# A change to a kernel

A Trainium2 kernel in Tile. Each change is traced through the code before it is run; then its result is given, and at the end why.

## The inputs

From the reference program:

~~~python
D_MODEL = 1024
BATCH = 1
SEQ = 256
DEPTH = 1
CTX_LEN = 256
GRID_W = 64
D_MIX = D_MODEL
HEAD_DIM = 64
FT_GROUPS = 4
FT_GDIM = 64
FT_CH = FT_GROUPS * FT_GDIM
ATT_HQ = 8
ATT_HKV = 2
ATT_GROUP = ATT_HQ // ATT_HKV
ATT_CH = ATT_HQ * HEAD_DIM
DN_HEADS = 4
DN_DIM = 64
DN_CH = DN_HEADS * DN_DIM
CONV_K = 3
CONV_CH = 3 * DN_CH
CHUNK = 64
QBLK = 128
D_FF = 4 * D_MODEL
ROPE_THETA = 10000.0
AXIS_DIM = HEAD_DIM // 2
ROT_PAIRS = AXIS_DIM // 2
EPS = 1e-6
_S_F = FT_CH
_S_AQ = _S_F + ATT_CH
_S_AK = _S_AQ + ATT_HKV * HEAD_DIM
_S_AV = _S_AK + ATT_HKV * HEAD_DIM
_S_DQKV = _S_AV + CONV_CH
_S_DZ = _S_DQKV + DN_CH
PROJ = _S_DZ + 4 * DN_HEADS
SPLITS = (_S_F, _S_AQ, _S_AK, _S_AV, _S_DQKV, _S_DZ)
DEPTH_2 = 2
Q_BLOCK = 128
HEADS_FOX = 6
HEADS_SB = 5
HEADS_DSA = 5
IDX_HEADS = 8
IDX_DIM = 64
DSA_TOPK_MAX = 256
D_FF_2 = 4 * D_MODEL
PLE_DIM = 256
LN_EPS = 1e-5
N_BRANCH = 3
NEG = -1e30
DEEPNORM_ALPHA = (2 * DEPTH_2) ** 0.25
DEEPNORM_BETA = (8 * DEPTH_2) ** -0.25
def setup_inputs(seed=0):
    out = dict(first_inputs(seed))
    for name, value in second_inputs(seed + 1).items():
        if name != "x":
            out[name + "_2"] = value
    return out
def setup_inputs(seed=0):
    import zlib
    import numpy as np
    out = dict(_drawn_inputs(seed))
    spreads = {}
    factors = {'ctx': 3.174,
     'norm1_g': 8.0,
     'norm2_g': 5.445,
     'q_norm_g': 8.0,
     'k_norm_g': 8.0,
     'a_log': 3.106,
     'o_norm_g': 8.0,
     'b_forget_2': 5.035}
    for name, (base, spread) in spreads.items():
        noise = np.random.default_rng([zlib.crc32(name.encode()), seed]).standard_normal(out[name].shape)
        drawn = base * np.exp(spread * noise) if base else spread * noise
        out[name] = jnp.asarray(drawn.astype(out[name].dtype))
    for name, factor in factors.items():
        out[name] = (out[name] * factor).astype(out[name].dtype)
    return out
~~~

## The kernel

This version passes the check below. Parts that the changes do not touch are left out, as marked.

~~~python
from contextlib import ExitStack
import numpy as np
import concourse.bass as bass
import concourse.tile as tile
from concourse import mybir
F32 = mybir.dt.float32
F32R = mybir.dt.float32r
I32 = mybir.dt.int32
AF = mybir.ActivationFunctionType
OP = mybir.AluOpType
AX = mybir.AxisListType
# ... lines 12 to 24 stand in the diff
    f4 = np.float32
    out = {}
    t = np.arange(128)
    same = (t[:, None] // 64) == (t[None, :] // 64)
    out["ident"] = np.eye(128)
    out["m_le"] = same & (t[:, None] <= t[None, :])
# ... lines 31 to 104 left out
class K:
# ... lines 106 to 114 left out
        self.table, self.now, self.before = None, [], []
        self.minus = self.nc.vector
    def t(self, shape, tag, bufs=None, dt=F32, pool=None):
        self.n += 1
        bufs = bufs or BUFS[tag]
        pool = pool or (self.keep if tag in KEEP else self.rawp if tag in WEIGHT else self.act)
        size = bufs * 4 * int(np.prod(shape[1:]))
        self.sizes[tag] = max(self.sizes.get(tag, 0), size)
        return pool.tile(shape, dt, name=f"{tag}_{self.n}", tag=tag, bufs=bufs)
    def ps(self, shape, tag):
        self.n += 1
        return self.psp.tile(shape, F32, name=f"{tag}_{self.n}", tag=tag, bufs=PSB[tag])
    def pair(self, tag_h, tag_l, shape):
        return self.t(shape, tag_h, dt=F32R), self.t(shape, tag_l, dt=F32R)
# ... lines 129 to 131 left out
    def c(self, name, rows=128):
# ... lines 133 to 140 left out
    def actv(self, out, in_, func, **kw):
        i = self.nc.scalar.activation(out, in_, func, **kw).ins
        tab = TABLES.get(func)
# ... lines 144 to 162 left out
        for _ in range(3):
# ... lines 164 to 190 left out
        raw, = self.load(parts, 8, n)[0]
# ... lines 192 to 232 left out
        self.ident = self.c("ident")
# ... lines 234 to 237 left out
        with self.tc.tile_pool(name="b1", bufs=1) as self.act, self.tc.tile_pool(name="p1", bufs=1, space=P) as self.psp:
# ... lines 239 to 257 left out
    def gemv_piece(self, j, stage=(("raw", 4), ("raw", 4))):
        nc = self.nc
        p = self.ps([128, 512], "pw")
        nc.tensor.matmul(p[0:32, :], self.ident[0:12, j:j + 1].to_broadcast([12, 32]), self.bm, start=True, stop=False)
        for k, raw in self.modload(j, stage):
            g = k % 4
            nc.tensor.matmul(p[32 * g:32 * g + 32, :], self.sc[:, k, :], raw, start=(0 < k < 4), stop=(k >= 4))
        part = self.t([128, 512], "md")
        nc.scalar.copy(part, p)
        return part
    def block1(self):
        nc, A = self.nc, self.A
        crow = self.t([24, 128], "md")
        nc.sync.dma_start(crow[0:8, :], A["c"][0].rearrange("(a b) -> a b", b=128))
        nc.sync.dma_start(crow[8:16, :], A["c_ctx"].rearrange("(a b) -> a b", b=128))
        nc.sync.dma_start(crow[16:24, :], A["norm1_g"][0].rearrange("(a b) -> a b", b=128))
        pc = self.ps([128, 24], "pa")
        nc.tensor.transpose(pc, crow, self.ident[0:24, 0:24])
        self.sc = self.t([128, 8, 32], "sc")
        nc.vector.memset(self.sc, 0.0)
        self.actv(self.sc[:, :, 0:1], pc[:, 0:8, None], AF.Silu)
# ... lines 279 to 285 stand in the diff
            xt = self.t([128, 1024], "g4")
            src = A["ctx"] if tl < 2 else A["x"]
            nc.sync.dma_start(xt, src[0, (tl % 2) * 128:(tl % 2) * 128 + 128, :])
            sq = self.t([128, 1024], "g4")
            r = self.rmsrow(xt, sq)
            nc.vector.tensor_scalar(sq, xt, r, None, op0=OP.mult)
            for c0 in range(0, 8, 4):
                p = self.ps([128, 4, 128], "pa")
                for c in range(4):
                    nc.tensor.transpose(p[:, c, :], sq[:, (c0 + c) * 128:(c0 + c + 1) * 128], self.ident)
                nc.vector.tensor_copy(xn[tl // 2][:, c0:c0 + 4, (tl % 2) * 128:(tl % 2) * 128 + 128], p)
        self.consts(1)
        self.hT = [self.pair("xTh", "xTl", [128, 4, 512]) for _ in range(2)]
        self.col = lambda a, b: A["w_in"][0][:, a:b]
        def columns(half):
            pcol = self.ps([128, 2, 4, 2], "pa")
            part = [self.gemv_piece(kind * 2 + half, (("a4", 2),) * 4 if half == kind == 1 else (("raw", 4), ("a4", 2), ("a4", 2)))
# ... lines 303 to 309 left out
            nc.vector.scalar_tensor_tensor(shb[:, 1], pcol[:, 1], 1.0,
                                           n1c[:, half * 4:half * 4 + 4, None].to_broadcast([128, 4, 2]),
                                           op0=OP.add, op1=OP.mult)
            return shb
        def modulate(half, shb):
            h, l = self.hT[half]
            cs = slice(half * 4, half * 4 + 4)
            for w in (0, 1):
                f = xn[w]
                for c in range(4):
                    fc = f[:, half * 4 + c, :]
                    sc, sh = shb[:, 1, c, 1 - w:2 - w], shb[:, 0, c, 1 - w:2 - w]
                    if w == 0:
                        nc.vector.tensor_scalar(fc, fc, sc, sh, op0=OP.mult, op1=OP.add)
                    else:
                        self.actv(fc, fc, AF.Identity, scale=sc, bias=sh)
                ts = slice(w * 256, w * 256 + 256)
# ... lines 327 to 329 left out
        shb.append(columns(1))
        modulate(0, shb[0])
        W.append(self.part_weights(1))
# ... lines 333 to 336 left out
        for j in range(6):
            nc.sync.dma_start(self.cw[:, j, :], A["conv_w"][0][:, j * 128:(j + 1) * 128].rearrange("k p -> p k"))
        grow = self.t([16, 512], "g2")
        nc.scalar.copy(grow, self.parts[0])
        kT = self.conv_kv(1, 2)
        self.gdn_gates(grow)
# ... lines 343 to 348 stand in the diff
        kvq = self.attn_proj()
        self.proj_dz()
        self.fourier()
        self.minus = nc.vector
        self.gdn_q(qT)
# ... lines 354 to 360 left out
        self.attention1(lambda: [self.mod_rest(*pieces.pop(0)) for _ in range(2) if pieces])
        for a in pieces:
            self.mod_rest(*a)
        self.xtok = [self.t([128, 1024], "xtok") for _ in range(2)]
# ... lines 365 to 367 left out
    def hx(self, k, ts=slice(256, 512)):
        return [a[:, k % 4, ts] for a in self.hT[k // 4]]
    def ws1(self, out, w, ts=slice(256, 512)):
# ... lines 371 to 377 left out
    def as1(self, outs, W):
        nc = self.nc
        for kw, h, l in W:
            for out, tl in outs:
                for i in range(h.shape[1]):
                    xh, xl = self.hx(kw + i, slice(tl * 128, tl * 128 + 128))
# ... lines 384 to 387 left out
    def part_weights(self, half):
        W = []
        for c0, n in self.PART:
            raw = self.t([128, 4, n], "raw" if n > 16 else "g1")
            self.nc.sync.dma_start(raw, self.col(c0, c0 + n)[half * 512:half * 512 + 512, :].rearrange(
                "(k p) f -> p k f", p=128))
            if n > 16:
                W.append(self.split(raw))
            else:
                W.append(self.pair("g1", "g1", [128, 4, 16]))
                self.hl(*W[-1], raw)
        return W
# ... lines 400 to 406 stand in the diff
                js = slice(j * 128, min(n, j * 128 + 128))
                for k in range(4):
                    xh, xl = self.hx(half * 4 + k, slice(0, 512))
                    nc.tensor.matmul(out, wh[:, k, js], xh, start=(half == k == 0), stop=False)
                    nc.tensor.matmul(out, wh[:, k, js], xl, start=False, stop=False)
                    nc.tensor.matmul(out, wl[:, k, js], xh, start=False, stop=(half == 1 and k == 3))
    def rmsrow(self, x, junk):
        nc = self.nc
        ss = self.t([128, 2], "ss")
        self.actv(junk, x, AF.Square, accum_out=ss[:, 0:1])
        nc.vector.tensor_scalar(ss[:, 0:1], ss[:, 0:1], 0.5 / 1024, 0.5e-6, op0=OP.mult, op1=OP.add)
        self.rsqrt(ss[:, 1:2], ss[:, 0:1], "nt")
        return ss[:, 1:2]
    def conv(self, y, p, js):
        nc = self.nc
        raw = self.t([128, 2, 258], "craw")
        nc.vector.memset(raw[:, :, 0:258:257], 0.0)
        nc.scalar.copy(raw[:, :, 1:257], p)
        for hs, j in js:
            nc.vector.tensor_scalar(y[:, hs], raw[:, hs, 1:257], self.cw[:, j, 1:2], None, op0=OP.mult)
            for k in (0, 2):
                nc.vector.scalar_tensor_tensor(y[:, hs], raw[:, hs, k:k + 256], self.cw[:, j, k:k + 1], y[:, hs],
                                               op0=OP.mult, op1=OP.add)
    def conv_kv(self, i, j0):
        dst = self.t([128, 2, 512], "g4")
        W = self.colunit([(0, self.col(1536, 1792))], 256) if i == 2 else None
        for pair in range(2):
            if W:
                p = self.ps([128, 512], "pw")
                self.ws1(p, W[pair], slice(0, 512))
            else:
                p = self.parts[1 + pair]
            self.conv(dst[:, pair].rearrange("p (s t) -> p s t", s=2), p.rearrange("p (s t) -> p s t", s=2),
                      ((slice(0, 2), j0 + pair),))
# ... lines 441 to 445 left out
        p = self.ps([128, 2, 256], "pw")
        for pair in range(2):
# ... lines 448 to 453 left out
        p = self.ps([128, 2, 256], "pw")
        for pair in range(2):
            self.ws1(p[:, pair], W[pair])
        self.dz = self.t([128, 2, 256], "dz")
        self.actv(self.dz, p, AF.Silu)
    def fourier(self):
# ... lines 460 to 462 left out
        pf = self.ps([128, 2, 256], "pw")
# ... lines 464 to 471 left out
            p = self.ps([128, 2, 256], "pa")
# ... lines 473 to 476 left out
        p = self.ps([128, 2, 256], "pa")
# ... lines 478 to 485 left out
    def attn_proj(self):
        nc, A = self.nc, self.A
        col = self.col
        g2 = self.t([128, 2, 64], "g2c")
        nc.sync.dma_start(g2[:, 0, :], self.bcast_row(A["q_norm_g"], 64))
        nc.sync.dma_start(g2[:, 1, :], self.bcast_row(A["k_norm_g"], 64))
        tab = self.t([128, 2, 2, 2, 64], "a2")
        rc = self.c("r1_cos").rearrange("p (t d) -> p t d", t=2)
        rs = self.c("r1_sin").rearrange("p (t a h d) -> p t a h d", t=2, a=2, h=2)
# ... lines 495 to 508 left out
                p = [self.ps([128, 256], "pw") for _ in range(2)]
# ... lines 510 to 514 left out
            p = [self.ps([128, 256], "pw") for _ in range(2)]
# ... lines 516 to 519 left out
    def attn_norm(self, kv, qa, tab, g2):
# ... lines 521 to 524 left out
        kd = self.t([128, 4, 2, 2, 2, 64], "xTh", dt=F32R)
        f = self.t([128, 4, 2, 64], "a4")
        nc.gpsimd.tensor_tensor(out=f[:, 0:2], in0=y[:, 0:2],
                                in1=g2[:, 1, None, None, :].to_broadcast([128, 2, 2, 64]), op=OP.mult)
        self.rope1(f[:, 2:4], y[:, 2:4], tab[:, 1])
        ff = f.rearrange("p t h d -> p (t h) d")[:, :, None, :].to_broadcast([128, 8, 2, 64])
        kdv = kd.rearrange("p t h a b d -> p (t h) a b d")
        nc.scalar.copy(kdv[:, :, 0], ff)
        nc.gpsimd.tensor_tensor(out=kdv[:, :, 1], in0=ff, in1=kdv[:, :, 0], op=OP.subtract)
        self.kT1 = [self.t([128, 2, 4, 128], "a4", dt=F32R) for _ in range(2)]
        for h in range(2):
            for a in range(2):
                pt = self.ps([128, 4, 128], "pa")
                for tl in range(4):
                    nc.tensor.transpose(pt[:, tl, :], kd[:, tl, h, a].rearrange("p b d -> p (b d)").bitcast(F32), self.ident)
                nc.scalar.copy(self.kT1[h][:, a], pt)
        y = self.t([128, 2, 8, 64], "a4")
        self.headnorm(y, qa, "a", nc.gpsimd)
        self.rope1(qa, y, tab[:, 0])
        qd = self.t([128, 2, 8, 2, 64], "xTl", dt=F32R)
        nc.scalar.copy(qd[:, :, :, 0], qa)
        nc.gpsimd.tensor_tensor(out=qd[:, :, :, 1], in0=qa, in1=qd[:, :, :, 0], op=OP.subtract)
        self.qT1 = [self.t([128, 4, 256], "a4", dt=F32R) for _ in range(2)]
        for kv in range(2):
            for tl in range(2):
                pt = self.ps([128, 4, 128], "pa")
                for h in range(4):
                    nc.tensor.transpose(pt[:, h, :], qd[:, tl, 4 * kv + h].rearrange("p b d -> p (b d)").bitcast(F32), self.ident)
                nc.scalar.copy(self.qT1[kv][:, :, tl * 128:(tl + 1) * 128], pt)
    def headnorm(self, y, src, tag, eng=None):
        nc = self.nc
        _, a, b, _ = src.shape
        self.actv(y, src, AF.Square)
        sx = self.t([128, 2, 16], "hnss" + tag)
        xs, rs = (sx[:, i, 0:a * b].rearrange("p (a b) -> p a b", b=b) for i in range(2))
        nc.vector.tensor_reduce(out=xs, in_=y, axis=AX.X, op=OP.add)
        nc.vector.tensor_scalar(xs, xs, 0.5 / 64, 0.5e-6, op0=OP.mult, op1=OP.add)
        self.rsqrt(rs, xs, "nt" + tag)
# ... lines 563 to 578 stand in the diff
        es, sums, po = {}, {}, {}
        def weights(kv, g, hp, tl):
            p = self.ps([128, 512], "pa")
            for a in range(2):
                nc.tensor.matmul(p, self.qT1[kv][:, 2 * g + hp, tl * 128:(tl + 1) * 128],
                                 self.kT1[kv][:, a].rearrange("p t k -> p (t k)"), start=(a == 0), stop=(a == 1))
            if (hp, tl) == (0, 0):
                sums[kv, g] = self.t([128, 2, 4], "ms")
            m = self.t([128, 2], "m1")
            nc.vector.tensor_reduce(out=m[:, 0:1], in_=p, axis=AX.X, op=OP.max)
            nc.vector.tensor_scalar(m[:, 1:2], m[:, 0:1], -0.125, None, op0=OP.mult)
            e = self.t([128, 512], "a2")
            i = 2 * tl + hp
            self.actv(e, p, AF.Exp, bias=m[:, 1:2], scale=0.125, accum_out=sums[kv, g][:, 0, i:i + 1])
            return e
        def values(kv, g, hp, tl, e):
            if (hp, tl) == (0, 0):
                po[kv, g] = self.ps([128, 2, 2, 64], "pw")
            o = po[kv, g]
            pt = self.ps([128, 4, 128], "pa")
            for k in range(4):
                nc.tensor.transpose(pt[:, k, :], e[:, k * 128:(k + 1) * 128], self.ident)
            pT = self.t([128, 4, 128], "a2")
            nc.scalar.copy(pT, pt)
            for k in range(4):
                nc.tensor.matmul(o[:, tl, hp, :], pT[:, k, :], self.av[:, k, kv * 64:(kv + 1) * 64],
                                 start=(k == 0), stop=(k == 3))
            if (hp, tl) != (1, 1):
# ... lines 607 to 609 left out
            ot = self.t([128, 4, 64], "craw")
            nc.vector.tensor_tensor(out=ot, in0=o.rearrange("p t h d -> p (t h) d"),
                                    in1=s[:, 1, :, None].to_broadcast([128, 4, 64]), op=OP.mult)
            pt = self.ps([128, 2, 128], "pa")
            for t in range(2):
                nc.tensor.transpose(pt[:, t, :], ot[:, 2 * t:2 * t + 2].rearrange("p h d -> p (h d)"), self.ident)
            ch = 2 + 2 * kv + g
# ... lines 617 to 625 left out
    def chunk(s, d):
        return s if d == 0 else 4 * (s // 4) + 3 - s % 4
# ... lines 628 to 630 left out
    def tr64(self, out, src, hs, ident=None):
        ident = self.ident[hs, hs] if ident is None else ident
# ... lines 633 to 636 left out
    def blocks(self, out, src, ident=None):
        for ch in range(out.shape[1]):
# ... lines 639 to 642 left out
    def gdn_gates(self, grow):
        nc, A = self.nc, self.A
        ident = self.ident
        HS = [slice(0, 64), slice(64, 128)]
        pgt = self.ps([128, 8, 16], "pg")
        for ch in range(8):
# ... lines 649 to 651 left out
        pv = pgt.rearrange("p c (k d a b) -> p c k d a b", k=2, d=2, a=2)
        al = self.t([128, 2, 2, 2], "al")
        for hp, hs in enumerate(HS):
# ... lines 655 to 668 left out
        be = self.be = self.t([128, 2, 8, 2], "be")
# ... lines 670 to 673 left out
        nc.vector.tensor_tensor(out=g, in0=y[:, 2], in1=al[:, 0, :, None, :].to_broadcast([128, 2, 8, 2]), op=OP.mult)
        nc.vector.tensor_scalar(be, be, 1.0, None, op0=OP.add)
        nc.vector.reciprocal(be, be)
        c_gt, c_ge, c_le = self.c("c_gt"), self.c("c_ge"), self.c("c_le")
        wide = lambda x: x.rearrange("p s a -> p (s a)")[:, :, None].to_broadcast([128, 8, 64])
        mask = lambda m: m[:, None, :].to_broadcast([128, 8, 64])
        flat = lambda x: x.rearrange("p s a c -> p (s a c)")
        rows = lambda x: x.rearrange("p s a c -> p (s a) c")
        def decay(out, d, w, m, lhs):
            G = self.t([128, 8, 64], "g2")
            nc.gpsimd.tensor_tensor(out=G, in0=wide(g[:, d, 4 * w:4 * w + 4]), in1=mask(m), op=OP.mult)
            p = self.ps([128, 512], "pg")
            nc.tensor.matmul(p, self.c(lhs), G.rearrange("p a c -> p (a c)"), start=True, stop=True)
            self.actv(flat(out), p, AF.Exp)
        self.N = self.t([128, 2, 8, 2, 64], "g8")
        self.QK = self.t([128, 2, 4, 2, 64], "g4")
        for w in range(2):
            for d in range(2):
                N = self.N[:, d, 4 * w:4 * w + 4]
                decay(N, d, w, (c_gt, c_ge)[d], ("m_le", "m_lt")[d])
                nc.vector.tensor_tensor(out=rows(N), in0=rows(N), in1=wide(be[:, d, 4 * w:4 * w + 4]), op=OP.mult)
        nc.gpsimd.tensor_tensor(out=rows(self.QK[:, 1]), in0=rows(self.N[:, 1, 4:8]), in1=mask(c_ge), op=OP.mult)
        decay(self.QK[:, 0], 0, 1, c_le, "m_gt")
        nc.gpsimd.tensor_tensor(out=rows(self.QK[:, 0]), in0=rows(self.QK[:, 0]), in1=mask(c_le), op=OP.mult)
        ps = self.ps([128, 3, 2, 8, 2], "pg")
        for d in range(2):
            up, after = (("m_le", "m_gt"), ("m_ge", "m_lt"))[d]
            nc.tensor.matmul(ps[:, 0, d], self.c(up), g[:, d], start=True, stop=True)
            nc.tensor.matmul(ps[:, 1, d], self.c(after), g[:, d], start=True, stop=True)
            nc.tensor.matmul(ps[:, 2, d], self.c(up), g[:, d], start=True, stop=False)
            nc.tensor.matmul(ps[:, 2, d], self.c(after), g[:, d], start=False, stop=True)
        ex = self.ex = self.t([128, 4, 2, 8, 2], "ex")
        self.actv(ex[:, 0:3], ps, AF.Exp)
# ... lines 707 to 712 stand in the diff
        for w in range(n):
            sq = self.t([128, 8, 64], "g2")
            self.actv(sq, pk[w].rearrange("p c a d -> p (c a) d"), AF.Square)
            nc.vector.tensor_reduce(out=sr[:, 0, 8 * w:8 * w + 8], in_=sq, axis=AX.X, op=OP.add)
        nc.vector.tensor_scalar(sr[:, 0], sr[:, 0], 0.5, 0.5e-6, op0=OP.mult, op1=OP.add)
        self.rsqrt(sr[:, 1], sr[:, 0], "ntg1")
        return sr[:, 1]
    def gdn_k(self, kT):
        nc = self.nc
        pk = []
        for w in range(2):
            pk.append(self.ps([128, 4, 2, 64], "pa"))
            self.blocks(pk[w], lambda hs, ch, pair: kT[hs, pair, (4 * w + ch) * 64:(4 * w + ch) * 64 + 64])
        rk = self.l2norm(pk, 2, "sr")
        self.kt = self.t([128, 8, 2, 64], "g4")
        self.kn = self.t([128, 8, 2, 64], "g4")
        dn = self.dramp.tile([128, 2, 8, 2, 64], F32, name="dn")
        for w in range(2):
            cs = slice(4 * w, 4 * w + 4)
            kt = self.kt[:, cs]
            nc.vector.tensor_tensor(out=kt.rearrange("p c a d -> p (c a) d"), in0=pk[w].rearrange("p c a d -> p (c a) d"),
                                    in1=rk[:, 8 * w:8 * w + 8, None].to_broadcast([128, 8, 64]), op=OP.mult)
            p = self.ps([128, 4, 2, 64], "pa")
            self.blocks(p, lambda hs, ch, pair: kt[hs, ch, pair, :])
            nc.scalar.copy(self.kn[:, cs], p)
            p = self.ps([128, 4, 2, 64], "pa")
            for ch in range(4):
                for pair in range(2):
                    for hs in (slice(0, 64), slice(64, 128)):
                        k = self.kn[hs, 4 * w + ch, pair, :]
                        nc.tensor.matmul(p[hs, ch, pair, :], k, k, start=True, stop=True)
            gm = self.t([128, 4, 2, 64], "g2")
            nc.vector.tensor_tensor(out=gm.rearrange("p c a d -> p (c a) d"), in0=p.rearrange("p c a d -> p (c a) d"),
                                    in1=self.c("c_gt")[:, None, :].to_broadcast([128, 8, 64]), op=OP.mult)
            for d in range(2):
# ... lines 748 to 753 stand in the diff
                "r d s a c -> (d s a) r c")[:, :, (q % 2) * 32:(q % 2) * 32 + 32])
        self.NQ = NQ
    def eliminate(self):
        nc = self.nc
        NQ = self.NQ
        TQ = self.t([128, 32, 32], "g4")
        nc.gpsimd.memset(TQ, 0.0)
        nc.gpsimd.memset(TQ.rearrange("p r c -> p (r c)")[:, 0:1024:33], 1.0)
        for j in range(31):
            n = 31 - j
            m = (n + 1) // 2
            parts = [(j + 1, j + 1 + m)] + ([(j + 1 + m, 32)] if n > 1 else [])
            tmps = []
            for a, b in parts:
                tmp = self.t([128, 256], "g1")[:, 0:(b - a) * (j + 1)].rearrange("p (a b) -> p a b", a=b - a)
                nc.vector.tensor_tensor(out=tmp, in0=NQ[:, a:b, j:j + 1].to_broadcast([128, b - a, j + 1]),
                                        in1=TQ[:, j:j + 1, 0:j + 1].to_broadcast([128, b - a, j + 1]), op=OP.mult)
# ... lines 771 to 791 stand in the diff
        for w in range(2):
            p = self.ps([128, 4, 2, 64], "pg")
            self.blocks(p, lambda hs, ch, pair: src[hs, pair, (4 * w + ch) * 64:(4 * w + ch) * 64 + 64])
            nc.scalar.copy(dst[:, 4 * w:4 * w + 4], p)
        return dst
    def gdn_q(self, qT):
        nc = self.nc
        pq = self.ps([128, 4, 2, 64], "pg")
        self.blocks(pq, lambda hs, ch, pair: qT[hs, pair, ch * 64:ch * 64 + 64])
        rq = self.l2norm([pq], 1, "srq")
        nc.vector.tensor_scalar(rq, rq, 0.125, None, op0=OP.mult)
        qt = self.t([128, 4, 2, 64], "g2")
        nc.vector.tensor_tensor(out=qt.rearrange("p c a d -> p (c a) d"), in0=pq.rearrange("p c a d -> p (c a) d"),
                                in1=rq[:, :, None].to_broadcast([128, 8, 64]), op=OP.mult)
        p = self.ps([128, 4, 2, 64], "pg")
        self.blocks(p, lambda hs, ch, pair: qt[hs, ch, pair, :])
        qn = self.t([128, 4, 2, 64], "g2")
        nc.scalar.copy(qn, p)
        self.qeg = self.t([128, 2, 4, 2, 64], "g4")
        for d in range(2):
            qe = self.t([128, 4, 2, 64], "g2")
            nc.gpsimd.tensor_tensor(out=qe, in0=qt if d == 0 else qt[:, ::-1],
                                    in1=self.ex[:, 0, d, 4:8, :, None].to_broadcast([128, 4, 2, 64]), op=OP.mult)
            p = self.ps([128, 4, 2, 64], "pg")
            self.blocks(p, lambda hs, ch, pair: qe[hs, ch, pair, :])
            nc.scalar.copy(self.qeg[:, d], p)
        p = self.ps([128, 4, 2, 64], "pg")
        for ch in range(4):
            for pair in range(2):
                for hs in (slice(0, 64), slice(64, 128)):
                    nc.tensor.matmul(p[hs, ch, pair, :], self.kn[hs, 4 + ch, pair, :], qn[hs, ch, pair, :],
                                     start=True, stop=True)
        for d in range(2):
            q = self.QK[:, d]
            nc.vector.tensor_tensor(out=q, in0=q, in1=p if d == 0 else p[:, ::-1], op=OP.mult)
    def log1p(self, out, e, u, t):
        nc = self.nc
        nc.vector.tensor_scalar(u, e, 1.0, None, op0=OP.add)
        self.actv(out, u, AF.Ln)
        nc.vector.tensor_scalar(t, u, -1.0, None, op0=OP.add)
        nc.vector.tensor_tensor(out=t, in0=e, in1=t, op=OP.subtract)
        nc.vector.reciprocal(u, u)
        nc.vector.tensor_tensor(out=t, in0=t, in1=u, op=OP.mult)
# ... lines 835 to 932 stand in the diff
        on = self.t([128, 1], "on")
# ... lines 934 to 947 stand in the diff
        pt = self.ps([128, 2, 256], "pg")
        for ch in range(4):
            for pair in range(2):
                for hs in HS:
                    self.tr64(pt[hs, pair, ch * 64:ch * 64 + 64], o[hs, ch, pair, :], hs)
        f = self.t([128, 2, 256], "g2")
        nc.vector.scalar_tensor_tensor(f, pt, on, self.dz, op0=OP.mult, op1=OP.mult)
# ... lines 955 to 960 left out
    def mod_rest(self, v, h):
# ... lines 962 to 964 left out
        acc = self.t([128, 512], "md")
        nc.gpsimd.memset(acc, 0.0)
        nc.sync.dma_start(acc[0:1, :], self.A["b_mod"][0:1, j * 512:(j + 1) * 512])
        for k, raw in self.modload(j, (("raw", 4), ("raw", 4))):
            eng.scalar_tensor_tensor(acc, raw, self.sc[:, k, 0:1], acc, op0=OP.mult, op1=OP.add)
        p = self.ps([128, 512], "pw")
        nc.tensor.matmul(p, self.one.to_broadcast([128, 128]), acc, start=True, stop=True)
        o = self.mb[v][:, h * 512:h * 512 + 512]
        if v == 2:
            nc.vector.scalar_tensor_tensor(o, p, 1.0, o, op0=OP.add, op1=OP.mult)
        else:
            nc.scalar.copy(o, p)
    def mix_mlp(self):
        nc, A = self.nc, self.A
        g1, sh2, a2, g2 = self.mb
# ... lines 980 to 1013 left out
        held = []
# ... lines 1015 to 1030 left out
        held = []
# ... lines 1032 to 1046 left out
            p = self.ps([128, 2, 256], "pw")
# ... lines 1048 to 1058 left out
    def layer(self, i):
# ... lines 1060 to 1065 left out
            q = self.ps([128, 2, 256], "pw")
# ... lines 1067 to 1069 left out
        def tokproj(parts, n, tag):
            o = self.t([128, 2, n], "q4")
            W = self.rowunit(parts, 8, n)
            pv = [self.ps([128, n], tag) for _ in range(2)]
# ... lines 1074 to 1081 left out
        q = self.ps([128, 256], "pw")
# ... lines 1083 to 1177 left out
                q = self.ps([128, 256], ("pw", "pd")[(c * 3 + b) % 2])
# ... lines 1179 to 1213 left out
        p = self.ps([128, 2, 256], "pd")
# ... lines 1215 to 1225 left out
        p = self.ps([128, 2, 256], "pd")[:, 0:n]
# ... lines 1227 to 1232 left out
    def topk(self, iq, ik, sv):
# ... lines 1234 to 1236 left out
        for tl in range(2):
            nk = 128 * (tl + 1)
            sc = self.t([128, 256], "tk")[:, 0:nk]
            for h in range(8):
                r0 = (h % 2) * 64
                p = self.ps([128, 256], "pd")[:, 0:nk]
# ... lines 1243 to 1277 left out
    def pv(self, po, v, pT):
# ... lines 1279 to 1281 left out
    def fox(self, i, fq, fk, fv, o):
# ... lines 1283 to 1296 left out
        pc = self.ps([128, 2, 6], "pf")
# ... lines 1298 to 1303 left out
        for h in range(6):
            pair, r0 = h // 2, (h % 2) * 64
            pk = self.ps([128, 256], "pf")
# ... lines 1307 to 1317 left out
            if h % 2:
                po = self.ps([128, 256], "pf")
                for hp in range(2):
                    hh = h - 1 + hp
                    self.pv(po[hp * 64:hp * 64 + 64, :], lambda k: fv[:, k, hh * 64:(hh + 1) * 64], pTs[hh])
                self.hl(o[0][:, pair, :], o[1][:, pair, :], po)
    def sb(self, sq, sk, sv, o, o7):
        nc = self.nc
        mask, tri, ones = self.c("sb_mask"), self.c("tri_ge"), self.c("ones")
        at = {}
        for group in ((0, 1), (2, 3, 4)):
# ... lines 1329 to 1331 left out
                p = self.ps([128, 384], "pb")
# ... lines 1333 to 1342 left out
            for h in group:
                z, e = zs[h], es[h]
                nc.vector.scalar_tensor_tensor(e, z, 0.0, e, op0=OP.max, op1=OP.add)
                pr = self.ps([128, 384], "pb")
# ... lines 1347 to 1352 left out
                if h % 2 or h == 4:
                    pair = h // 2
                    po = self.ps([128, 256], "pb")
# ... lines 1356 to 1362 left out
    def dsa(self, dq, dk, sv, sel, o, o7):
        nc = self.nc
        pTs = {}
        for h in range(5):
            pair, r0 = h // 2, 64 if h == 4 else (h % 2) * 64
            pTs[h] = self.softmax(dq[r0:r0 + 64, pair, :], dk[r0:r0 + 64, :], sel, "pd", "dst")
            if h % 2 or h == 4:
                po = self.ps([128, 256], "pd")
# ... lines 1371 to 1383 left out
            q = self.ps([128, 2, 128], "pw")
# ... lines 1385 to 1391 left out
            q = [self.ps([128, 512], "pw") for _ in range(2)]
# ... lines 1393 to 1398 left out
            qs = [self.ps([128, 256], "pw") for _ in range(2)]
# ... lines 1400 to 1426 left out
~~~

## The check

Each version is built for the chip and then run in the instruction-level simulator with its race detector on. The run must end, and the outputs must be finite and agree with the reference within bounds. A version can fail by a data race, a semaphore race, a deadlock, NaN or inf, wrong values, a read of memory that it has not written, or a refusal by the build. The simulator fills memory that was never written with NaN and refuses most reads of bytes that still belong to an earlier tile. Tile gives a tile its slot at its first write; tiles of one tag take their slots in the order in which the code first writes them, while other ready work may be reordered; a deadlock over slots is found when the kernel is built. The race detector takes semaphore waits and drains, with what follows from them, as order. Queue order serves between TensorE's matmuls and transposes, except in the row-tile case below; on another engine it does not order a compute instruction's write after an earlier compute instruction's read, whatever the distance. It also counts as data races, when nothing orders them, two engines on one PSUM bank and 32-partition quadrant, reads included; two matmuls from different row tiles of one tiling mode into one bank and quadrant; and two Pool instructions in which different Q7 cores both read or both write the same 16 partitions, the cores being counted from each operand's start partition. A wait on an engine's compute instruction covers its earlier compute instructions. Most reads of SBUF or PSUM bytes last written under another tensor's name are refused, padding included.

## Change 1, to the kernel above

~~~diff
--- before.py
+++ after.py
@@ -12,13 +12,13 @@
 NEG = -1e30
 ALPHA = 4.0 ** 0.25
 TABLES = {AF.Silu: "silu", AF.Sigmoid: "sigmoid", AF.Exp: "exp", AF.Ln: "ln"}
-PSB = {"pw": 2, "pg": 3, "pa": 3, "pf": 2, "pb": 2, "pd": 2}
+PSB = {"pw": 2, "pg": 2, "pc": 1, "pa": 3, "pf": 2, "pb": 2, "pd": 2}
 KEEP = ("cst0", "eps", "xtok", "xTh", "xTl")
 WEIGHT = ("raw", "wh", "wl")
 BUFS = {"raw": 3, "wh": 3, "wl": 3, "cst0": 1, "eps": 1, "xtok": 2, "xTh": 2, "xTl": 2,
-        "g8": 2, "g4": 6, "g2": 6, "md": 2, "bm": 1, "sr": 2, "kd": 2, "srq": 1, "nt": 2, "ntg1": 2, "hnssg": 1, "hnssa": 2, "ntg": 1, "nta": 2, "g1": 4, "S": 5, "vn": 5, "craw": 1, "a4": 6, "a2": 4, "dz": 1, "sc": 1,
+        "g8": 2, "g4": 7, "g2": 4, "no": 1, "craw": 1, "md": 2, "bm": 1, "sr": 2, "kd": 2, "srq": 1, "nt": 2, "ntg1": 2, "hnssg": 1, "hnssa": 2, "ntg": 1, "nta": 2, "g1": 4, "S": 5, "vn": 5, "a4": 5, "a2": 4, "dz": 1, "sc": 1,
         "crow": 1, "n1c": 1, "shb": 2, "cw": 1, "g2c": 1, "gt": 1, "be": 1, "gg": 1, "ex": 1,
-        "al": 1, "on": 1, "sp": 1, "ss": 4, "m1": 4, "ms": 2,
+        "al": 1, "on": 1, "eb": 1, "sp": 1, "ss": 4, "m1": 4, "ms": 2,
         "q4": 7, "k1": 3, "gr": 1, "mb": 2, "fx": 7, "sbt": 6, "dst": 5, "tk": 5, "rp": 3, "ffh": 2, "ffl": 2, "selm": 1,
         "lf": 1, "bf": 1, "cq": 1, "m2": 8, "m8": 4, "bnst": 2, "bnmv": 2}
 def const_tables():
@@ -279,7 +279,7 @@
         self.actv(self.sc[:, :, 1:2], pc[:, 8:16, None], AF.Silu)
         n1c = self.t([128, 8], "n1c")
         nc.vector.tensor_copy(n1c, pc[:, 16:24])
-        self.bm = self.t([12, 512], "craw")
+        self.bm = self.t([12, 512], "dz")
         nc.sync.dma_start(self.bm, A["b_mod"][0].rearrange("(a b) -> a b", b=512))
         xn = [self.t([128, 8, 256], "g8") for _ in range(2)]
         for tl in range(4):
@@ -343,6 +343,8 @@
         self.gdn_k(kT)
         vT = self.conv_kv(2, 4)
         self.vt = self.tokens(vT)
+        self.bv = self.t([128, 8, 2, 64], "g4")
+        nc.gpsimd.tensor_tensor(out=self.bv, in0=self.vt, in1=self.be[:, 0, :, :, None].to_broadcast([128, 8, 2, 64]), op=OP.mult)
         qT = self.proj_q()
         self.eliminate()
         self.minus = nc.gpsimd
@@ -400,7 +402,7 @@
     def proj_part(self, half, W):
         nc = self.nc
         if half == 0:
-            self.parts = [self.ps([16, 512], "pg")] + [self.ps([128, 512], "pg") for _ in range(2)]
+            self.parts = [self.ps([16, 512], "pc")] + [self.ps([128, 512], "pg") for _ in range(2)]
         for i, (c0, n) in enumerate(self.PART):
             wh, wl = W[i]
             for j, out in enumerate(self.parts[max(0, 2 * i - 1):2 * i + 1]):
@@ -563,16 +565,19 @@
         (eng or nc.vector).tensor_tensor(out=y, in0=src, in1=rs[:, :, :, None].to_broadcast([128, a, b, 64]), op=OP.mult)
     def rope1(self, out, y, tab):
         nc = self.nc
-        nh = y.shape[2]
-        r = self.t([128, 2, 8, 64], "a4")[:, :, 0:nh]
-        nc.gpsimd.tensor_tensor(out=out, in0=y, in1=tab[:, 0, :, None, :].to_broadcast([128, 2, nh, 64]), op=OP.mult)
-        for a in range(2):
-            for hh in range(2):
-                o = a * 32 + hh * 16
-                i = a * 32 + (1 - hh) * 16
-                nc.gpsimd.tensor_tensor(out=r[:, :, :, o:o + 16], in0=y[:, :, :, i:i + 16],
-                                        in1=tab[:, 1, :, None, o:o + 16].to_broadcast([128, 2, nh, 16]), op=OP.mult)
-        nc.gpsimd.tensor_tensor(out=out, in0=out, in1=r, op=OP.add)
+        for h0 in range(0, y.shape[2], 4):
+            nh = min(4, y.shape[2])
+            hs = slice(h0, h0 + nh)
+            r = self.t([128, 2, 4, 64], "a2")[:, :, 0:nh]
+            nc.gpsimd.tensor_tensor(out=out[:, :, hs], in0=y[:, :, hs], in1=tab[:, 0, :, None, :].to_broadcast([128, 2, nh, 64]),
+                                    op=OP.mult)
+            for a in range(2):
+                for hh in range(2):
+                    o = a * 32 + hh * 16
+                    i = a * 32 + (1 - hh) * 16
+                    nc.gpsimd.tensor_tensor(out=r[:, :, :, o:o + 16], in0=y[:, :, hs, i:i + 16],
+                                            in1=tab[:, 1, :, None, o:o + 16].to_broadcast([128, 2, nh, 16]), op=OP.mult)
+            nc.gpsimd.tensor_tensor(out=out[:, :, hs], in0=out[:, :, hs], in1=r, op=OP.add)
     def attention1(self, between):
         nc = self.nc
         units = [(kv, g, hp, tl) for kv in range(2) for g in range(2) for hp in range(2) for tl in range(2)]
@@ -707,6 +712,11 @@
         nc.gpsimd.tensor_tensor(out=ex[:, 3, 0], in0=ex[:, 0, 0], in1=be[:, 0], op=OP.mult)
         nc.gpsimd.tensor_copy(ex[:, 3, 1], ex[:, 0, 1])
         nc.gpsimd.tensor_tensor(out=ex[:, 1, 1], in0=ex[:, 1, 1], in1=be[:, 1], op=OP.mult)
+        eb = self.eb = self.t([128, 2, 8, 2, 2], "eb")
+        nc.gpsimd.memset(eb, 0.0)
+        for hp, hs in enumerate(HS):
+            nc.gpsimd.tensor_copy(eb[hs].rearrange("p d s a h -> p (d s a) h")[:, :, hp],
+                                  ex[hs, 1].rearrange("p d s a -> p (d s a)"))
     def l2norm(self, pk, n, tag):
         nc = self.nc
         sr = self.t([128, 2, 8 * n], tag)
@@ -748,6 +758,9 @@
                 N = self.N[:, d, cs]
                 nc.vector.tensor_tensor(out=N, in0=N, in1=gm if d == 0 else gm[:, ::-1], op=OP.mult)
             nc.sync.dma_start(dn[:, :, cs].rearrange("p d s a c -> p d (s a c)"), self.N[:, :, cs].rearrange("p d s a c -> p d (s a c)"))
+        self.no = self.t([128, 2, 8, 2, 32], "no")
+        nc.gpsimd.tensor_copy(self.no.rearrange("p d s a c -> p (d s a) c"),
+                              self.N.rearrange("p d s a c -> p (d s a) c")[:, :, 0:32])
         NQ = self.t([128, 32, 32], "g4")
         for q in range(4):
             nc.sync.dma_start(NQ[q * 32:q * 32 + 32], dn[q * 32:q * 32 + 32].rearrange(
@@ -771,21 +784,22 @@
                 tmps.append(tmp)
             for (a, b), tmp in zip(parts, tmps):
                 nc.vector.tensor_tensor(out=TQ[:, a:b, 0:j + 1], in0=TQ[:, a:b, 0:j + 1], in1=tmp, op=OP.subtract)
-        TQT = self.t([128, 32, 32], "g4")
+        TQT = NQ
         nc.vector.tensor_copy(TQT, TQ.rearrange("p r c -> p c r"))
         dt = self.dramp.tile([2, 128, 32, 32], F32, name="dt")
         nc.sync.dma_start(dt[0], TQ)
         nc.sync.dma_start(dt[1], TQT)
-        self.TT = self.t([128, 2, 8, 2, 64], "g8")
-        nc.gpsimd.memset(self.TT, 0.0)
+        self.TT = [self.t([128, 8, 2, 128], "g8") for _ in range(2)]
+        for x in self.TT:
+            nc.gpsimd.memset(x, 0.0)
         self.X = self.t([128, 8, 2, 32], "g2")
         for q in range(4):
             b = q % 2
             rs = slice(q * 32, q * 32 + 32)
             blk = lambda x, d: dt[x, q * 32 + d * 16:q * 32 + d * 16 + 16].rearrange("u r c -> r u c")
             for d in range(2):
-                nc.sync.dma_start(self.TT[rs, d].rearrange("p s a c -> p (s a) c")[:, :, b * 32:b * 32 + 32], blk(1 - d, d))
-            nc.sync.dma_start(self.X[rs].rearrange("p s a c -> p (s a) c"), blk(b, b))
+                nc.sync.dma_start(self.TT[d][rs].rearrange("p s a c -> p (s a) c")[:, :, q * 32:q * 32 + 32], blk(1 - d, d))
+            self.last_load = nc.sync.dma_start(self.X[rs].rearrange("p s a c -> p (s a) c"), blk(b, b))
     def tokens(self, src):
         nc = self.nc
         dst = self.t([128, 8, 2, 64], "g4")
@@ -835,98 +849,92 @@
         nc.vector.tensor_tensor(out=out, in0=out, in1=t, op=OP.add)
     def gdn_main(self):
         nc = self.nc
-        HS = [slice(0, 64), slice(64, 128)]
-        N, TT, X = self.N, self.TT, self.X
-        self.vn, self.S = [], []
-        S = self.t([128, 2, 2, 64], "S")
-        nc.gpsimd.memset(S, 0.0)
-        self.S.append(S)
+        N, TT, X = self.no, self.TT, self.X
         wB = [self.t([128, 2, 2, 2, 128], "xtok") for _ in range(2)]
-        kB = [self.t([128, 2, 2, 128], "kd") for _ in range(2)]
-        for t in wB + kB:
+        for t in wB:
             nc.gpsimd.memset(t, 0.0)
-        for s0 in range(0, 8, 2):
-            ss = slice(s0, s0 + 2)
-            pz = self.ps([128, 2, 2, 2, 32], "pg")
-            pv = self.ps([128, 2, 2, 2, 32], "pg")
-            z = self.t([128, 2, 2, 2, 32], "g1")
+        for w in range(2):
+            ss = slice(4 * w, 4 * w + 4)
+            pz = self.ps([128, 2, 4, 2, 32], "pg")
+            pv = self.ps([128, 2, 4, 2, 32], "pg")
+            z = self.t([128, 2, 4, 2, 32], "g2")
             for hp in range(2):
                 a, b = hp * 64, hp * 64 + 32
                 for d in range(2):
-                    for sl in range(2):
+                    for sl in range(4):
                         for pair in range(2):
-                            rhs = TT[b:b + 32, 0, s0 + sl, pair, 32:64] if d == 0 else X[b:b + 32, s0 + sl, pair, :]
-                            i = nc.tensor.matmul(pz[a:a + 32, d, sl, pair, :], N[b:b + 32, d, s0 + sl, pair, 0:32], rhs,
+                            s = 4 * w + sl
+                            rhs = TT[0][b:b + 32, s, pair, b:b + 32] if d == 0 else X[b:b + 32, s, pair, :]
+                            i = nc.tensor.matmul(pz[a:a + 32, d, sl, pair, :], N[b:b + 32, d, s, pair, :], rhs,
                                                  start=True, stop=True, tile_position=(b, a))
-                            if s0 == 0:
+                            if s == 0:
                                 self.behind(i, self.fence)
             for hp in range(2):
                 a = hp * 64
                 nc.scalar.copy(z[a:a + 32], pz[a:a + 32])
             for hp in range(2):
                 a, b = hp * 64, hp * 64 + 32
-                for sl in range(2):
+                for sl in range(4):
                     for pair in range(2):
-                        nc.tensor.matmul(pv[a:a + 32, 0, sl, pair, :], X[a:a + 32, s0 + sl, pair, :], z[a:a + 32, 0, sl, pair, :],
+                        s = 4 * w + sl
+                        nc.tensor.matmul(pv[a:a + 32, 0, sl, pair, :], X[a:a + 32, s, pair, :], z[a:a + 32, 0, sl, pair, :],
                                          start=True, stop=True, tile_position=(a, a))
                         nc.tensor.matmul(pv[b:b + 32, 1, sl, pair, :], z[a:a + 32, 1, sl, pair, :],
-                                         TT[a:a + 32, 1, s0 + sl, pair, 0:32], start=True, stop=True, tile_position=(a, b))
+                                         TT[1][a:a + 32, s, pair, a:a + 32], start=True, stop=True, tile_position=(a, b))
             for hp in range(2):
                 a, b = hp * 64, hp * 64 + 32
-                nc.scalar.mul(TT[a:a + 32, 0, ss, :, 32:64], pv[a:a + 32, 0], -1.0)
-                nc.scalar.mul(TT[b:b + 32, 1, ss, :, 0:32], pv[b:b + 32, 1], -1.0)
-            rows = lambda x: x.rearrange("p s a c -> p (s a) c")
-            tb = self.t([128, 2, 2, 64], "g1")
-            tg = self.t([128, 2, 2, 2, 64], "g2")
-            nc.gpsimd.tensor_tensor(out=tb, in0=TT[:, 0, ss], in1=self.be[:, 0, ss, :, None].to_broadcast([128, 2, 2, 64]),
-                                    op=OP.mult)
+                nc.scalar.mul(TT[0][a:a + 32, ss, :, b:b + 32], pv[a:a + 32, 0], -1.0)
+                nc.vector.tensor_scalar(TT[1][b:b + 32, ss, :, a:a + 32], pv[b:b + 32, 1], -1.0, None, op0=OP.mult)
+        self.u, self.S = [], [None]
+        for s in range(8):
+            ek = self.t([128, 2, 2, 64], "g1")
             for d in range(2):
-                nc.gpsimd.tensor_tensor(out=tg[:, d], in0=TT[:, d, ss],
-                                        in1=self.ex[:, 3, d, ss, :, None].to_broadcast([128, 2, 2, 64]), op=OP.mult)
-            pu = self.ps([128, 2, 2, 2, 64], "pg")
-            pw = self.ps([128, 2, 2, 2, 64], "pg")
-            for sl in range(2):
+                nc.gpsimd.tensor_tensor(out=ek[:, d], in0=self.kt[:, self.chunk(s, d)],
+                                        in1=self.ex[:, 3, d, s, :, None].to_broadcast([128, 2, 64]), op=OP.mult)
+            if s < 7:
+                kd = self.t([128, 2, 2, 128], "kd")
                 for d in range(2):
-                    ch = self.chunk(s0 + sl, d)
-                    for pair in range(2):
-                        for hs in HS:
-                            nc.tensor.matmul(pu[hs, d, sl, pair, :], tb[hs, sl, pair, :] if d == 0 else TT[hs, 1, s0 + sl, pair, :],
-                                             self.vt[hs, ch, pair, :], start=True, stop=True)
-                            nc.tensor.matmul(pw[hs, d, sl, pair, :], self.kt[hs, ch, pair, :], tg[hs, d, sl, pair, :],
-                                             start=True, stop=True)
-            u = self.t([128, 2, 2, 2, 64], "g2")
-            nc.vector.tensor_copy(u, pu)
-            w = wB[s0 // 2 % 2]
-            for hp, hs in enumerate(HS):
-                nc.scalar.copy(w[hs].rearrange("p d s a c -> p (d s a) c")[:, :, hp * 64:hp * 64 + 64],
-                               pw[hs].rearrange("p d s a c -> p (d s a) c"))
-            for sl in range(2):
-                s = s0 + sl
-                S = self.S[s]
-                if s < 7:
-                    kd = kB[s % 2]
-                    for d in range(2):
-                        for hp, hs in enumerate(HS):
-                            nc.gpsimd.tensor_tensor(out=kd[hs, d, :, hp * 64:hp * 64 + 64], in0=self.kt[hs, self.chunk(s, d)],
-                                                    in1=self.ex[hs, 1, d, s, :, None].to_broadcast([64, 2, 64]), op=OP.mult)
-                    Sn = self.t([128, 2, 2, 64], "S")
-                    nc.gpsimd.tensor_tensor(out=Sn, in0=S, in1=self.ex[:, 2, :, s, :, None].to_broadcast([128, 2, 2, 64]),
-                                            op=OP.mult)
-                pn = self.ps([128, 2, 2, 64], "pg")
-                for d in range(2):
-                    for pair in range(2):
-                        nc.tensor.matmul(pn[:, d, pair, :], w[:, d, sl, pair, :], S[:, d, pair, :], start=True, stop=True)
-                vn = self.t([128, 2, 2, 64], "vn")
-                nc.vector.tensor_tensor(out=vn, in0=u[:, :, sl], in1=pn, op=OP.subtract)
-                self.vn.append(vn)
-                if s == 7:
-                    continue
-                pS = self.ps([128, 2, 2, 64], "pg")
-                for d in range(2):
-                    for pair in range(2):
-                        nc.tensor.matmul(pS[:, d, pair, :], kd[:, d, pair, :], vn[:, d, pair, :], start=True, stop=True)
-                nc.vector.tensor_tensor(out=Sn, in0=Sn, in1=pS, op=OP.add)
-                self.S.append(Sn)
+                    nc.gpsimd.tensor_tensor(out=kd[:, d].rearrange("p a (h c) -> p a h c", h=2),
+                                            in0=self.kt[:, self.chunk(s, d), :, None, :].to_broadcast([128, 2, 2, 64]),
+                                            in1=self.eb[:, d, s, :, :, None].to_broadcast([128, 2, 2, 64]), op=OP.mult)
+            p = self.ps([128, 2, 2, 2, 64], "pg")
+            for d in range(2):
+                for pair in range(2):
+                    T = TT[d][:, s, pair, :]
+                    nc.tensor.matmul(p[:, 0, d, pair, :], T, (self.bv, self.vt)[d][:, self.chunk(s, d), pair, :], start=True, stop=True)
+                    nc.tensor.matmul(p[:, 1, d, pair, :], T, ek[:, d, pair, :], start=True, stop=True)
+            w = wB[s // 2 % 2][:, s % 2]
+            for hs in (slice(0, 64), slice(64, 128)):
+                nc.scalar.copy(w[hs, :, :, hs], p[hs, 1])
+            u = self.t([128, 2, 2, 64], "vn")
+            nc.vector.tensor_copy(u, p[:, 0])
+            self.u.append(u)
+            DP = [(d, pair) for d in range(2) for pair in range(2)]
+            if 0 < s < 7:
+                p = self.ps([128, 2, 2, 128], "pg")
+                for d, pair in DP:
+                    nc.tensor.matmul(p[:, d, pair, :], w[:, d, pair, :], kd[:, d, pair, :], start=True, stop=True)
+                if s % 2:
+                    AA = self.t([128, 2, 2, 2, 128], "g4")
+                M = AA[:, 1 - s % 2]
+                for d, pair in DP:
+                    nc.vector.scalar_tensor_tensor(M[:, d, pair, :], self.ident, self.ex[:, 2, d, s, pair:pair + 1],
+                                                   p[:, d, pair, :], op0=OP.mult, op1=OP.subtract)
+            if s >= 4:
+                p = self.ps([128, 2, 2, 64], "pg")
+                for d, pair in DP:
+                    nc.tensor.matmul(p[:, d, pair, :], w[:, d, pair, :], self.QK[:, d, s - 4, pair, :], start=True, stop=True)
+                q = self.qeg[:, :, s - 4]
+                nc.vector.tensor_tensor(out=q, in0=q, in1=p, op=OP.subtract)
+            if s < 7:
+                p = self.ps([128, 2, 2, 64], "pc")
+                for d, pair in DP:
+                    nc.tensor.matmul(p[:, d, pair, :], kd[:, d, pair, :], u[:, d, pair, :], start=True, stop=(s == 0))
+                    if s:
+                        nc.tensor.matmul(p[:, d, pair, :], M[:, d, pair, :], self.S[s][:, d, pair, :], start=False, stop=True)
+                S = self.t([128, 2, 2, 64], "S")
+                nc.vector.tensor_copy(S, p)
+                self.S.append(S)
     def gdn_out(self):
         nc, A = self.nc, self.A
         HS = [slice(0, 64), slice(64, 128)]
@@ -934,14 +942,14 @@
         for hs in HS:
             nc.sync.dma_start(on[hs], A["o_norm_g"][0].rearrange("(d a) -> d a", a=1))
         po = self.ps([128, 4, 2, 64], "pg")
-        for ch in range(4):
+        for ch in (1, 2, 0, 3):
             for pair in range(2):
                 for hs in HS:
                     for d in range(2):
                         s = ch if d == 0 else 3 - ch
                         nc.tensor.matmul(po[hs, ch, pair, :], self.qeg[hs, d, s, pair, :], self.S[4 + s][hs, d, pair, :],
                                          start=(d == 0), stop=False)
-                        nc.tensor.matmul(po[hs, ch, pair, :], self.QK[hs, d, s, pair, :], self.vn[4 + s][hs, d, pair, :],
+                        nc.tensor.matmul(po[hs, ch, pair, :], self.QK[hs, d, s, pair, :], self.u[4 + s][hs, d, pair, :],
                                          start=False, stop=(d == 1))
         o = self.t([128, 4, 2, 64], "g2")
         self.headnorm(o, po, "g")
~~~

### Trace

1. Hunks in order:
   - Tags: `pg` 3→2, new `pc` 1, `g4` 6→7, `g2` 6→4, `a4` 6→5, new `no` and `eb`.
   - `self.bm` moves from `craw` to `dz`.
   - `self.bv` is added on Pool in `g4`.
   - `parts[0]` moves to `pc`.
   - `rope1` is split by four heads, with `r` in `a2`.
   - `eb` is built from `ex[:,1]`.
   - `self.no` copies the first 32 columns of N.
   - `TQT = NQ`; TT becomes two block-diagonal `g8` tiles.
   - `gdn_main` is rewritten with M, `self.u` and an in-place `qeg`.
   - `gdn_out` has a new chunk order and reads `self.u`.

2. Space. `g4` +4096, `g2` −4096, `no` (2·8·2·32·4) +4096, `a4` −4096, `eb` +256. `craw` stays at least 2064 B because of conv's `[128, 2, 258]`, and `dz` is 2048 B with either user. The new g8 tiles are 8·2·128·4 = 8192 B, as xn was. AA and wB are 4096 B, z is 2048 B, ek is 1024 B. Net growth is 256 B, and the full total cannot be formed. PSUM is 2+2+1+3 = 8 banks, as before; layer 2's visible tags pw, pf, pb, pd also total 8.

3. Does `bm` in `dz` outlive its slot? Its reader is `gemv_piece`, called in `columns`, ahead of `proj_dz`. The one slot passes from bm to dz in code order. Closed.

4. `g8`, two slots. xn[0], xn[1], N, TT[0], TT[1]: N takes xn[0]'s slot and TT[0] takes xn[1]'s. TT[1] needs N gone. N's last readers are the `dn` DMAs and the copy to `self.no`, all in `gdn_k`, and `gdn_main` now starts with `N, TT, X = self.no, ...`. No cycle.

5. `g4`, seven slots. After `gdn_k`: QK, kt, kn, NQ (4). vT and vt make 6. bv follows, and vT is dead after `tokens`. TQ gives QK, kt, kn, NQ, vt, bv, TQ = 7. TQT takes no slot. After eliminate, NQ and TQ die, and qeg makes 6. kn dies at the QK product in `gdn_q`. In `gdn_main`: QK, kt, vt, bv, qeg = 5, leaving two for AA at s=1 and 3. The AA at s=5 waits for the s=1 one, last read at s=2. It fits. Fourier's middle lines are left out; for `g4` it still has two free slots, as before.

6. `g2`, four slots. In `gdn_q`: X, qt, qn, qe = 4, and the second qe waits for TensorE's read of the first. If qT has this tag, it is dead once pq is filled, before qt. In `gdn_main`: X and two z. In `gdn_out`: o and f. Users in the omitted lines of fourier and the gates cannot be counted.

7. `a4`, five slots. In `attn_norm`, if kv/av, qa and y carry the tag: those three, f, then kT1 pieces replacing y and f. Next av, qa, kT1×2, y = 5. qT1[0] takes y's slot, and qT1[1] takes qa's after `qd` is formed, which precedes the transposes. The moved `r` was the sixth. In `a2`, tab plus two r tiles fit in four. For k, nh=2 gives one trip; for q, h0=0 and 4 each cover four heads. Arithmetic is unchanged.

8. `pg`/`pc`. parts[1], parts[2] hold both `pg` slots until `conv_kv(1, 2)` reads them, before `pgt`. `gdn_q` holds pq and p: two. `gdn_main`: pz and pv: two; then p, M's p and qeg's p in turn. `gdn_out`: po and pt: two. `pc` is free after `nc.scalar.copy(grow, self.parts[0])`. Closed.

9. Pool cores and `eb`. The copy at hs=64..127 runs on cores 0–3, while the memset of those partitions ran on cores 4–7. Both write eb, so Tile's tracked write dependence gives a semaphore wait. The source `ex[hs, 1]` follows the in-place product on `ex[:, 1, 1]`, a tracked read-after-write. Later reads of eb are full width and depend on the copies. `ex[:, 1]` has no visible later reader, and the old half-partition kd writes are gone. Shapes are [64,32] on both sides.

10. `TQT = NQ`. Does the transpose overwrite live data? The last NQ read is at j=30; the copy follows and is a tracked write-after-read. Its source is TQ, a different tile. `dt[1]` reads it afterwards.

11. TT layout. For q=3, partitions 96–127 receive columns 96–127; (s a)=16 matches 16 u entries. For hp=1, a=64, b=96: `TT[0][b:b+32, s, pair, b:b+32]` is that block. The off-diagonals go to (64:96, 96:128) in TT[0] and (96:128, 64:96) in TT[1]; everything else is zero from memset.

12. Tiled matmuls. pz quadrant 0 comes from row tile 32 and quadrant 2 from row tile 96. pv quadrants 0 and 1 come from row tile 0, and 2 and 3 from row tile 64. No bank and quadrant takes two row tiles. `z[a:a+32]` is fully written for 4 sl × 2 pair × 2 d × 32 columns = 512 floats. ScalarE reads pv quadrants 0/2, VectorE reads 1/3. The fence now covers s=0 only, which alters scheduling rather than data.

13. Values. `p[:,0]` = T·(βv) for d=0 and T·v for d=1, the same as before since tb scaled T's contraction rows. `p[:,1]` = T·ek, so w is [token, kdim], block-diagonal through `w[hs, :, :, hs]`; wB's other halves are memset.
   The old update is eS + kdᵀ(u − wS). The new one is kdᵀu + MᵀS with M = eI − wᵀkd, and Mᵀ = eI − kdᵀw. They agree. At s=0, S is zero and `if s:` skips M. `self.S` is [None, S1..S7], so `S[4+s]` exists for s=0..3.

14. Output. The qeg term applied to S plus QKᵀ-style lhsT applied to (u − wS) equals QK·u plus (qeg − wᵀQK) applied to S. The line `matmul(p, w, QK[:, d, s - 4, pair])` gives [kdim, token], qeg's layout, and both use the step index. All four steps s=4..7 are updated. Five `vn` and five `S` slots hold indices 4–7 at the end.

15. Accumulation in `pc`. Could the start of (0,1) precede the M matmul of (0,0), clearing the bank's bits? The Trainium skill's PSUM page says a `first_mm` clears the whole bank in its quadrants. In issue order each pair closes before the next starts, and TensorE queue order is kept for two writes to one bank. The same holds for `po` under order (1,2,0,3). Closed in code order.

16. Operands. `scalar_tensor_tensor` has ident in SBUF, a [128,1] SBUF scalar and one PSUM input, all starting at partition 0. Pool touches only SBUF. `tensor_tensor(out=q, in0=q, in1=p)` has one PSUM input. Legal.

17. Weighing. No fault follows from the printed lines. The riskiest new access is TT[1] in N's slot, closed by `N, TT, X = self.no, self.TT, self.X`. What remains is slot demand of `g2` in omitted lines and slightly different rounding. The forecast is a pass.

Verdict before the run: it passes the check (chance of passing: 77 in 100).

### Result

The version passed the check.

## Why change 1 passed

A near version deadlocked:

~~~text
DeadlockException: Deadlock detected!
Tile md_432_2506 (needed by I-2507, InstMemset from kernel.py::971) is waiting for a slot of tag 'md' of pool 'b1' (bufs=2); all of that tag's slots are held by md_400_2384, md_404_2402.
Tile raw_438_2533 (needed by I-2534, InstDMACopy from kernel.py::253) is waiting for a slot of tag 'raw' of pool 'raw' (bufs=3); all of that tag's slots are held by raw_433_2509, raw_434_2515, raw_437_2527.
Tile a4_284_1678 (needed by I-1680, InstTensorTensor from kernel.py::575) is waiting for a slot of tag 'a4' of pool 'b1' (bufs=5); all of that tag's slots are held by a4_210_1103, a4_220_1218, a4_275_1634, a4_276_1635, a4_281_1660.
[cut]
~~~

From that version to this one:

~~~diff
--- before.py
+++ after.py
@@ -566,14 +566,17 @@
     def rope1(self, out, y, tab):
         nc = self.nc
-        nh = y.shape[2]
-        r = self.t([128, 2, 8, 64], "a4")[:, :, 0:nh]
-        nc.gpsimd.tensor_tensor(out=out, in0=y, in1=tab[:, 0, :, None, :].to_broadcast([128, 2, nh, 64]), op=OP.mult)
-        for a in range(2):
-            for hh in range(2):
-                o = a * 32 + hh * 16
-                i = a * 32 + (1 - hh) * 16
-                nc.gpsimd.tensor_tensor(out=r[:, :, :, o:o + 16], in0=y[:, :, :, i:i + 16],
-                                        in1=tab[:, 1, :, None, o:o + 16].to_broadcast([128, 2, nh, 16]), op=OP.mult)
-        nc.gpsimd.tensor_tensor(out=out, in0=out, in1=r, op=OP.add)
+        for h0 in range(0, y.shape[2], 4):
+            nh = min(4, y.shape[2])
+            hs = slice(h0, h0 + nh)
+            r = self.t([128, 2, 4, 64], "a2")[:, :, 0:nh]
+            nc.gpsimd.tensor_tensor(out=out[:, :, hs], in0=y[:, :, hs], in1=tab[:, 0, :, None, :].to_broadcast([128, 2, nh, 64]),
+                                    op=OP.mult)
+            for a in range(2):
+                for hh in range(2):
+                    o = a * 32 + hh * 16
+                    i = a * 32 + (1 - hh) * 16
+                    nc.gpsimd.tensor_tensor(out=r[:, :, :, o:o + 16], in0=y[:, :, hs, i:i + 16],
+                                            in1=tab[:, 1, :, None, o:o + 16].to_broadcast([128, 2, nh, 16]), op=OP.mult)
+            nc.gpsimd.tensor_tensor(out=out[:, :, hs], in0=out[:, :, hs], in1=r, op=OP.add)
     def attention1(self, between):
         nc = self.nc
~~~

The tightest place is the `a4` pool tag, cut from 6 buffers to 5. When the query rotation runs in `attn_norm`, both `kT1` tiles, `y` and two earlier tiles (likely the value and query projections, allocated in omitted lines) are all live. That is five.

In the near version `rope1` also took `r = self.t([128, 2, 8, 64], "a4")`, a sixth. The write of `r` reads `y`, so `y` cannot be released before `r` has a slot.

The message fits. `a4_284` is wanted by the TensorTensor that writes `r`. The held names include `a4_275` and `a4_276`, consecutive as in the two-tile `self.kT1` list. Four `pt` allocations then lead to `a4_281`, which is `y`. The `md` and `raw` waits are likely work queued behind it.

This version writes `r = self.t([128, 2, 4, 64], "a2")`. Each such tile is 2048 bytes, the size of `tab`, and `a2` has four buffers: `tab` plus the two query trips need three. The query call covers heads 0 to 3 and 4 to 7, and the key call two heads in one trip, so the arithmetic is unchanged.

The deciding rule comes from the message: a tile waits while all slots of its tag are held. The old kernel had the same `r` line, protected by the sixth `a4` buffer.

On a chip. No chip run of this version is shown, and a pass in the simulator leaves that open.

The trace in hindsight. The forecast was right. Step 7 decided it: "av, qa, kT1×2, y = 5" and "The moved `r` was the sixth" fit the count of five held names and the waiting tile. Step 7 assumed the tags of the two earlier tiles from left-out lines; the message shows two further `a4` holders but does not name their roles. Step 6 left `g2` users in omitted lines open and step 5 did the same for fourier; the pass settles both for the build. The last step ranked `TT[1]` in N's slot as riskiest, while the demonstrated danger was the one step 7 had closed.

To carry over. When a tag loses a buffer, count its live tiles at the fullest point, including temporaries inside helpers whose write reads a tile of that same tag. Then count the tag that receives a moved temporary.
